# A change to a kernel

A Trainium2 kernel in raw Bass. Each change is traced through the code before it is run; then its result is given, and at the end why.

## The inputs

From the reference program:

~~~python
D_MODEL = 1024
BATCH = 1
SEQ = 256
DEPTH = 2
N_A = DEPTH // 2
N_B = DEPTH - N_A
HEAD_DIM = 64
N_MIX_HEADS = 12
N_KV_GROUPS = 2
HEADS_PER_GROUP = N_MIX_HEADS // N_KV_GROUPS
N_MEM_HEADS = 4
N_MEM = 256
L_CMP = 32
CMP_STRIDE = 16
CMP_HIDDEN = 256
L_SEL = 64
TOP_N = 16
WINDOW = 512
Q_BLOCK = 128
D_FF = 2816
CONV_WIDTH = 3
ROPE_THETA = 10000.0
EPS = 1e-6
NEG = -1e30
FORCE_BONUS = 1e4
MIX_W = N_MIX_HEADS * HEAD_DIM
MEM_W = N_MEM_HEADS * HEAD_DIM
BRANCH_KV_W = 6 * N_KV_GROUPS * HEAD_DIM
GATE_W = 3 * N_MIX_HEADS
A_IN = MIX_W + BRANCH_KV_W + GATE_W + MEM_W
B_IN = MIX_W + MEM_W
SHARED_W = 2 * MIX_W + N_MIX_HEADS
GRID_W = 64
CTX_LEN = 256
N_MIXERS = 3
NORM_EPS = 1e-6
N_MOD = 6
MLA_HEADS = 8
MLA_Q_LORA = 512
MLA_KV_LORA = 256
MLA_NOPE = 128
MLA_ROPE = 64
MLA_V = 128
CONV_DIM = D_MODEL
GQA_HEADS = 16
GQA_KV_HEADS = 8
GQA_HEAD_DIM = 128
MOE_GROUPS = 4
MOE_EXPERTS_PER_GROUP = 8
MOE_EXPERTS = MOE_GROUPS * MOE_EXPERTS_PER_GROUP
MOE_TOP_K = 2
MOE_FF = 512
def setup_inputs(seed=0):
    out = dict(first_inputs(seed))
    for name, value in second_inputs(seed + 1).items():
        if name != "x":
            out[name + "_2"] = value
    return out
def setup_inputs(seed=0):
    import zlib
    import numpy as np
    out = dict(_drawn_inputs(seed))
    spreads = {}
    factors = {'attn_norm': 3.7,
     'mem_norm': 8.0,
     'conv_b': 3.093,
     'a_gate_b': 8.0,
     'a_cmp_b1': 8.0,
     'a_cmp_b2': 4.691,
     'kv_norm': 3.705,
     'b_fgate': 32.208,
     'mla_g_q_2': 8.0,
     'mla_g_kv_2': 4.776,
     'moe_b_group_2': 20.368,
     'moe_b_expert_2': 10.257,
     'norm_ffn_g_2': 3.324}
    for name, (base, spread) in spreads.items():
        noise = np.random.default_rng([zlib.crc32(name.encode()), seed]).standard_normal(out[name].shape)
        drawn = base * np.exp(spread * noise) if base else spread * noise
        out[name] = __import__('jax').numpy.asarray(drawn.astype(out[name].dtype))
    for name, factor in factors.items():
        out[name] = (out[name] * factor).astype(out[name].dtype)
    return out
~~~

## The kernel

This version passes the check below. Parts that the changes do not touch are left out, as marked.

~~~python
from contextlib import ExitStack
import numpy as np
import concourse.bass as bass
from concourse import mybir
D = 1024
S = 256
L_CTX = 256
P = 128
KT = D // P
TC = S // P
EPS = 1e-6
DEPTH = 2
HD = 64
NH = 12
NG = 2
# ... lines 16 to 24 left out
L_CMP, CMP_STRIDE, CMP_HID = 32, 16, 256
# ... lines 26 to 28 left out
D_FF = 2816
FT = D_FF // P
TAPS = 3
SCALE_A = HD ** -0.5
NEG = -1e30
# ... lines 34 to 39 left out
E = G * EPG
FF = 512
SLOTS, WIDE = 32, 3
ROWS = SLOTS * WIDE
FFK = FF // P
BPE = 3
# ... lines 46 to 48 left out
BW = 512
# ... lines 50 to 52 left out
NB = n_blocks(2 * S)
ROUNDS = NB // WIDE
FAR = 4096.0
# ... lines 56 to 89 left out
def shape_constants():
# ... lines 91 to 97 left out
    causal = np.where(t_ <= s_, 0.0, -NEG).astype(f)
# ... lines 99 to 104 left out
    end = (np.arange(N_CMP) * CMP_STRIDE + L_CMP - 1)
# ... lines 106 to 121 left out
    at = np.arange(n) // N_CMP * (S // CMP_STRIDE) + np.arange(n) % N_CMP
    c["fold"] = (s_ % (P // 4) == at[None, :]).astype(f)
    c["iota"] = np.tile(np.arange(P, dtype=f), (P, 1))
    e = np.arange(E)
    r = np.zeros((P, 4, E), f)
    r[:E, 0] = e[:, None] < e[None, :]
    r[:, 1] = WIDE * e // 2
    r[np.arange(E - 1), 2, e[1:]] = 1.0
    r[E - 1, 2, E - 1] = 2 * NB
    r[:E, 3, 0] = (e + 1) % BPE - e % BPE
# ... lines 132 to 144 stand in the diff
    fp32, bf16, i32 = mybir.dt.float32, mybir.dt.bfloat16, mybir.dt.int32
    ALU = mybir.AluOpType
    ACT = mybir.ActivationFunctionType
    AX = mybir.AxisListType
    ctx = ExitStack()
    with ctx:
        def sb(name, shape, dt=fp32):
            return ctx.enter_context(nc.sbuf_tensor(name, shape, dt))
# ... lines 153 to 158 left out
        c_res = sb("c_res", [P, TC, D])
        hT = sb("hT", [P, KT, 4 * P])
        const = {n: sb("c_" + n, [P, w]) for n, w in CONST_W.items()}
# ... lines 162 to 172 left out
        ps = ctx.enter_context(nc.psum_tensor("ps", [P, BANKS, BW], fp32))
        y_rows = [nc.dram_tensor(f"y_rows{l}", [ROUNDS * ROWS, D], fp32, kind="Internal").ap() for l in range(DEPTH)]
        def area(lo, *shape, parts=P):
            n = int(np.prod(shape))
            assert lo + n <= WORK, (lo, shape)
            v = work[0:parts, lo:lo + n]
            names = "abcd"[:len(shape)]
            if len(shape) == 1:
                return v
            return v.rearrange(f"p ({' '.join(names)}) -> p {' '.join(names)}", **dict(zip(names, shape)))
        class Signal:
            def __init__(self, name):
                self.sem = ctx.enter_context(nc.semaphore(name))
# ... lines 186 to 194 left out
            def at(self, k):
                return k + self.base
        slot_full = [ctx.enter_context(nc.semaphore(f"slot_full{i}")) for i in range(9)]
        tail_full = [ctx.enter_context(nc.semaphore(f"tail_full{i}")) for i in range(9)]
        chunk_used = ctx.enter_context(nc.semaphore("chunk_used"))
        const_loaded = ctx.enter_context(nc.semaphore("const_loaded"))
        first_loaded = ctx.enter_context(nc.semaphore("first_loaded"))
        ident_loaded = ctx.enter_context(nc.semaphore("ident_loaded"))
        head_loaded = ctx.enter_context(nc.semaphore("head_loaded"))
        x_loaded = [ctx.enter_context(nc.semaphore(f"x_loaded{c}")) for c in range(TC)]
# ... lines 205 to 211 stand in the diff
            "dcum_pe", "dcum_act", "dcum_dve", "ctx_turned", "xf_done", "zdiag_done", "z_ready", "z_copied", "x_scaled", "x_turned",
            "ckv_ready", "ckv_copied", "cq_ready", "cq_copied", "cq_turn_ready", "cq_turned", "q_squared",
            "ckv_turn_ready", "ckv_turned", "kpe_roped", "kpe_turn_ready", "kpe_turned", "qp_ready", "qp_copied_a",
# ... lines 215 to 237 stand in the diff
            for name in names:
                for s in st[name].values():
# ... lines 240 to 242 left out
        xh = area(XH, 2, D)
        part_sums = area(XH, 4, D // 32)
# ... lines 245 to 323 left out
        cz = area(9732, 2, S)
# ... lines 325 to 330 stand in the diff
        xeT = hflat[:, 0:KT * ROWS].rearrange("p (k n) -> p k n", k=KT)
        onehot = hflat[:, 768:768 + TC * ROWS].rearrange("p (t r) -> p t r", t=TC)
        rel = hflat[:, 960:960 + 2 * TC * ROUNDS].rearrange("p (q b) -> p q b", q=2 * TC)
        hmT = hflat[:, 1024:1024 + FFK * ROWS].rearrange("p (k n) -> p k n", k=FFK)
# ... lines 335 to 339 left out
        zeros = area(6144, D)
        gb2 = hflat[:, 2560:2560 + D].rearrange("p (a d) -> p a d", a=1)
        fN = area(16384, TC, D)
        y01 = [fN, area(0, 2, D)]
        diag2 = area(15136, KT, P)
        tab_i = area(18560, 4, NB, parts=1).bitcast(i32)
# ... lines 346 to 351 stand in the diff
        lg, ae, ee, sc, eq = (area(RB + 80 * i, R_, EPG) for i in range(5))
# ... lines 353 to 360 left out
        nb_i = area(RB + 1064, P).bitcast(i32)
# ... lines 362 to 388 left out
        def nsa_units():
            units = []
            for c in range(TC):
                for h in range(NH):
# ... lines 393 to 399 left out
                    if h % HPG == HPG - 1:
                        streams = []
                        for par in range(2):
                            rows = [(projA[:, t, KV0 + (3 + 2 * b) * NG * HD + g * HD:][:, 0:HD],
# ... lines 404 to 478 left out
        st = {}
        def norm_stage(name, T, width=D, same_rows=False):
# ... lines 481 to 493 left out
        def ffn_stage(name, loads=1):
# ... lines 495 to 497 left out
            st["mod_" + name] = Stage(mod_landed_0=16 * (passes // 2), mod_landed_1=16 * (passes // 2), mod_used=passes,
                                      mod_ready=passes // 4, mod_copied=passes // 4, mod_summed=passes // 4,
                                      mod_done=passes // 4)
        def gate_stage(name, streams):
            st[name] = Stage(gate_diags=streams, gate_ready=2 * streams, gate_copied=2 * streams)
        def expert_stages(T, tag):
            nb = ROUNDS
            st["ent" + tag] = Stage(squares_done=2 * T, rvar_done=T, rstd_done=T, rstd_ready=T, turn_ready=2 * T,
                                    turned_a=2 * T, zdiag_done=1, z_ready=2, z_copied=2)
            st["route" + tag] = Stage(aux_loaded=64, route_pe=7, route_dve=7, route_act=1)
            st["moe" + tag] = Stage(
# ... lines 509 to 527 stand in the diff
        st["wo0"] = Stage(banks_ready=2 * TC, dve_evac=2 * TC)
        raw_stage("normF0", 2 * TC, diag=1)
        ffn_stage("ffn0")
# ... lines 531 to 535 left out
        st["dcum"] = Stage(aux_loaded=16, dcum_act=2, dcum_pe=1, dcum_dve=4)
        evac_stage("headsB", 56 // 4)
        attn_stage("fgt")
        st["ctxN"] = Stage(squares_done=2 * TC, rvar_done=1, rstd_done=1, rstd_ready=1, rows_scaled=TC)
# ... lines 540 to 578 left out
            def at(i):
                w, c = i // T, i % T
                return t[:, c, lo[w]:lo[w] + widths[w]], ps[:, i % BANKS, 0:widths[w]], 1.0
# ... lines 582 to 589 left out
        def heads_out(rows, scaled, order=None, banks=None):
            def at(i):
                g, bank = (order[i], banks[i]) if order else (i, i % BANKS)
                n = rows[g]
                return (headsT[0:n, 4 * g:4 * g + 4, :], ps[0:n, bank, :].rearrange("p (a b) -> p a b", a=4),
                        -SCALE_A if g in scaled else 1.0)
# ... lines 596 to 615 left out
        def _(sp):
            for c in range(TC):
                sp.dma_start(x_res[:, c, :], dram["x"][c * P:(c + 1) * P, :]).then_inc(x_loaded[c], 16)
            def load(n):
                if MOE_AT[0] <= n < MOE_AT[0] + RING:
                    done = st["moe0"]["quarter_done"]
                    sp.wait_ge(done.sem, done.at(12 * (ROUNDS - 1) + 4 * (n % BPE + 1)))
# ... lines 623 to 627 left out
                if name == "cmp":
                    sp.dma_start(ring[HD:P, n % RING, 0:w], dram["dense"][RUN[n] + 1, 0:HD, 0:w])                        .then_inc(st["cmp1"][f"upper_landed_{n - first_of('cmp')}"].sem, 16)
# ... lines 630 to 725 left out
        def _(pe):
# ... lines 727 to 739 left out
                ins = nc.tensor.transpose(out, rows, const["ident"][0:k, 0:k])
# ... lines 741 to 798 left out
                pe.wait_ge(s["diag_done"].sem, s["diag_done"].end)
                nc.tensor.matmul(ps[:, bank, 0:n], const["ones"][:], d, start=True, stop=True)\
# ... lines 801 to 856 left out
                    pe.wait_ge(s["out_done"].sem, s["out_done"].at(group + 1))
# ... lines 858 to 877 left out
                        pe.wait_ge(s["out_done"].sem, s["out_done"].at(g))
# ... lines 879 to 927 left out
            def ffn(name, norm_name, beside=None):
# ... lines 929 to 961 left out
                        ins = nc.tensor.matmul(ps[32 * q:32 * q + 32, 3, :], const["ones"][:, 0:32], mod_acc[i % 2][:, q, :],
                                               start=True, stop=True)
# ... lines 964 to 969 left out
                        ins = nc.tensor.transpose(ps[:, 2, t * P:(t + 1) * P], mod_sum[:, t * P:(t + 1) * P], const["ident"][:])
                    ins.then_inc(ms["mod_summed"].sem, 1)
                rel = owed[0]
# ... lines 973 to 988 left out
            def row_pair(name, j, bank):
                s = st[name]
                d = row_diag[int(name[-1])][j]
                pe.wait_ge(s["gate_diags"].sem, s["gate_diags"].at(j + 1))
                for h in range(2):
                    mm(ps[:, bank + h, :], const["ones"][:], d[:, 4 * h:4 * h + 4, :], True, True, s["gate_ready"].sem)
            def entry(o_name, lhs, tag, w=None, begun=0, done=None):
# ... lines 996 to 1022 left out
                mm(ps[:, 3, 0:G + E], const["ones"][:], swS, True, True, r["route_pe"].sem)
# ... lines 1024 to 1034 left out
                for h in range(2):
                    cols = slice(h * BW, (h + 1) * BW)
                    mm(ps[:, 4 + h, :], zdiag, fN[:, 1, cols], True, False)
                    mm(ps[:, 4 + h, :], const["ident"][:], rowS[:, cols], False, True, e["z_ready"].sem)
            def route(name):
# ... lines 1040 to 1052 left out
                mm(ps[:, 3, E:2 * E], nbT[0:E, :], const["ones"][0:E, 0:E], True, True, s["route_pe"].sem)
                pe.wait_ge(g2["gate_diags"].sem, g2["gate_diags"].end)
                pe.wait_ge(e["turned_a"].sem, e["turned_a"].end)
                for h in range(2):
                    mm(ps[:, 7 - h, :], const["ones"][:], diag2[:, 4 * h:4 * h + 4, :], True, True, g2["gate_ready"].sem)
# ... lines 1058 to 1062 left out
            def experts(name, T):
# ... lines 1064 to 1075 left out
                def rows_T(b):
                    pe.wait_ge(s["rows_copied_a"].sem, s["rows_copied_a"].at(b + 1))
                    pe.wait_ge(s["rows_copied_v"].sem, s["rows_copied_v"].at(b + 1))
                    for h in range(2):
                        for k in range(4):
                            rows = xe[0:ROWS, :].rearrange("t (p k) -> t k p", k=KT)[:, 4 * h + k, :]
# ... lines 1082 to 1084 left out
                def turn_last():
                    m = st["comb" + name[-1]]
                    pe.wait_ge(m["weights_picked"].sem, m["weights_picked"].end)
                    for t in range(T):
                        tr(ps[0:ROWS, 0, t * P:(t + 1) * P], onehot_w[:, 0, t, :], m["last_turned"].sem if t == T - 1 else None)
# ... lines 1090 to 1101 left out
                def turn(b, first=False, more=True):
                    here = pe.value_load(tab_i[0:1, 0, bass.ds(b * WIDE, 1)], min_val=0, max_val=BPE - 1)
                    pe.wait_ge(s["xT_done"].sem, s["xT_done"].at(b * 2 + 2))
                    if not first:
                        pe.wait_ge(s["hidden_done"].sem, s["hidden_done"].at(b))
# ... lines 1107 to 1116 left out
                    for h in range(2):
                        if h == 0:
                            pe.wait_ge(s["hidden_done"].sem, s["hidden_done"].at(b + 1))
                        for k in range(2):
                            rows = hm[0:ROWS, :].rearrange("t (p k) -> t k p", k=FFK)[:, 2 * h + k, :]
# ... lines 1122 to 1127 stand in the diff
                        if k == 2 and more:
                            rows_T(b + 1)
                        both_copied(b, 8 + k)
                        if k % 2 == 0:
                            pe.wait_ge(s["hT_done"].sem, s["hT_done"].at(b * 2 + (k // 2 + 1)))
                        for h in range(2):
                            ins = product(5 + h, hmT, here, 2, k, k, D, h * BW, k == 0, k == FFK - 1)
                        ins.then_inc(done.sem, 1)
                rows_of(0, first=True)
# ... lines 1137 to 1142 stand in the diff
                m = st["comb" + name[-1]]
                pe.wait_ge(m["y_fetched_1"].sem, m["y_fetched_1"].end)
                for h in range(2):
                    mm(ps[:, 2 + h, :], diag_w, y01[1][:, 1, h * BW:(h + 1) * BW], True, False)
                pe.wait_ge(m["hot_ready"].sem, m["hot_ready"].end)
                for c in range(T):
                    for h in range(2):
                        if c == 0:
                            pe.wait_ge(m["last_ready"].sem, m["last_ready"].at(h + 1))
                        mm(ps[:, 2 * c + h, :], hot[0:ROWS, c, :], ym[0:ROWS, h * BW:(h + 1) * BW], c == 0, True,
                           m["last_spread"].sem)
# ... lines 1154 to 1170 left out
            rows_gemm("projA", lhs, TC, a_cols[1:2], first=2)
            pe.wait_ge(s["turned_v"].sem, s["turned_v"].end)
            rows_gemm("projA", lhs, TC, a_cols[2:3], first=4)
            s, e = st["cmp1"], st["projA"]
            for name in ("act_evac", "dve_evac"):
                pe.wait_ge(e[name].sem, e[name].at(2))
            for kind in range(2):
                for c in range(TC):
# ... lines 1179 to 1185 stand in the diff
                pe.wait_ge(upper.sem, upper.end)
                w = take().rearrange("p (j n) -> p j n", n=CMP_HID)
                u = headsT[:, B_CK + 4 * kind:B_CK + 4 * kind + 4, :].rearrange("p a (m b) -> p (a m) b", b=CMP_STRIDE)
                for j in range(CMP_STRIDE):
                    q = (j % 4) * (P // 4)
                    mm(ps[q:q + CMP_COLS, 2 + kind, 0:CMP_HID], u[:, 0:CMP_COLS, j], w[:, j, :],
                       j < 4, j >= 12, s["hid_ready"].sem if j == CMP_STRIDE - 1 else None)
                used()
            def fold_quarters():
                for kind in range(2):
                    pe.wait_ge(s["hid_copied"].sem, s["hid_copied"].at(kind + 1))
                    for t in range(2):
                        mm(ps[:, 4 + kind, t * (P // 4):t * (P // 4) + NG * N_CMP], cmp_sum[:, kind, t * P:(t + 1) * P], fold, True, True,
                           s["fold_ready"].sem if t == 1 else None)
            rows_gemm("mem0", lambda k, c: hT[:, k, S + c * P:S + (c + 1) * P], TC, [BW], between=fold_quarters)
            pe.wait_ge(e["dve_evac"].sem, e["dve_evac"].end)
            pe.wait_ge(s["gelu_done"].sem, s["gelu_done"].end)
# ... lines 1203 to 1405 left out
            out_done = st["mla"]["out_done"]
            def moe(o_name, lhs, tag, *begun):
# ... lines 1408 to 1448 left out
        def _(act):
            for name in FIRST:
                act.dma_start({**const, **small}[name][:], dram[name])\
                    .then_inc(ident_loaded if name == "ident" else first_loaded, 16)
# ... lines 1453 to 1488 left out
            def attention(name, beside={}):
                s, units = st[name], ATT[name]
                n = len(units)
                for i in range(n + LAG + 1):
# ... lines 1493 to 1506 left out
                    if u >= 0 and units[u]["out"] is not None:
# ... lines 1508 to 1512 left out
                        nc.scalar.copy(dst, src).then_inc(s["out_done"].sem, 1)
# ... lines 1514 to 1520 left out
                    for step in beside.get(i, ()):
                        step()
# ... lines 1523 to 1528 stand in the diff
                        if i:
# ... lines 1530 to 1536 left out
            def row_pair(name, j, bank):
                s = st[name]
                row = (gate_row[int(name[-1])], rowG, rowS)[j]
                for h in range(2):
                    act.wait_ge(s["gate_ready"].sem, s["gate_ready"].at(2 * j + h + 1))
                    nc.scalar.copy(row[:, h * BW:(h + 1) * BW], ps[:, bank + h, :]).then_inc(s["gate_copied"].sem, 1)
            def experts(name, T):
# ... lines 1544 to 1550 left out
                def silu(b):
                    act.wait_ge(done.sem, done.at(b * 12 + 4))
                    if b:
                        act.wait_ge(s["hidden_done"].sem, s["hidden_done"].at(b))
                    nc.scalar.activation(sgm[0:ROWS, :], ps[0:ROWS, 2, :], ACT.Silu).then_inc(s["gate_silu"].sem, 1)
                def third(b):
                    return act.value_load(tab_i[0:1, 0, b * WIDE + 2:b * WIDE + 3], min_val=0, max_val=BPE - 1)
                def copy(b, there, j):
# ... lines 1559 to 1561 left out
                    if b or j >= 2:
                        act.wait_ge(done.sem, done.at(b * 12 + j - 1))
# ... lines 1564 to 1573 stand in the diff
                after(act, "route" + name[-1])
                there = third(0)
                copy(0, there, 0)
                row_half(0)
                copy(0, there, 1)
# ... lines 1579 to 1589 stand in the diff
                    for j in range(6, 10):
                        copy(b, there, j)
                    here = there
                    if b + 1 < ROUNDS:
# ... lines 1594 to 1597 left out
                    if b + 1 < ROUNDS:
# ... lines 1599 to 1618 left out
            def route(tag):
# ... lines 1620 to 1627 left out
                for h in range(2):
                    act.wait_ge(g2["gate_ready"].sem, g2["gate_ready"].at(h + 1))
                    nc.scalar.copy(gb2[:, 0, h * BW:(h + 1) * BW], ps[:, 7 - h, :]).then_inc(g2["gate_copied"].sem, 1)
# ... lines 1631 to 1651 left out
            for kind in range(2):
                act.wait_ge(s["fold_ready"].sem, s["fold_ready"].at(kind + 1))
# ... lines 1654 to 1656 left out
                ins.then_inc(s["gelu_done"].sem, 1)
# ... lines 1658 to 1699 left out
            squares_after(st["ffn0"]["dve_evac"], "normA1", by_tile)
# ... lines 1701 to 1782 left out
            def moe(o_name, tag):
# ... lines 1784 to 1816 left out
        def _(v):
            tt, ts, stt = nc.vector.tensor_tensor, nc.vector.tensor_scalar, nc.vector.scalar_tensor_tensor
# ... lines 1819 to 1864 left out
            def residual_turned(name, norm_name, gain):
# ... lines 1866 to 1879 left out
                ins.then_inc(t_["diag_done"].sem, 1)
# ... lines 1881 to 1904 left out
            def closing_norm(name):
# ... lines 1906 to 1912 left out
                stt(x_res[:, 1, :], x_res[:, 1, :], rstd_x[:, 1:2], fg_row, mult, mult).then_inc(s["rows_scaled"].sem, 1)
# ... lines 1914 to 1990 left out
            def ffn(name, norm_name, beside=None):
# ... lines 1992 to 1995 left out
                ccols = small["ccol"][:].rearrange("p (k s) -> p k s", s=2)
# ... lines 1997 to 2003 stand in the diff
                token_scale = rstdB.unsqueeze(1).broadcast_to([P, 2, S])
# ... lines 2005 to 2010 left out
                def conv(t, par):
# ... lines 2012 to 2014 left out
                    w = lambda tap, f: convw[:, tap, t + f * FT:t + f * FT + 1]
# ... lines 2016 to 2068 left out
            def row_diags(name, layer):
# ... lines 2070 to 2073 left out
                for d, cols in zip(row_diag[layer], (mod[:, layer, 2 * KT:3 * KT, 0], gsm[:], mod[:, layer, 3 * KT:4 * KT, 0])):
                    tt(d, const["ident"][:].unsqueeze(1).broadcast_to([P, KT, P]),
                       cols.unsqueeze(2).broadcast_to([P, KT, P]), mult).then_inc(s["gate_diags"].sem, 1)
            def entry(o_name, layer):
# ... lines 2078 to 2080 left out
                v.wait_ge(g1["gate_copied"].sem, g1["gate_copied"].end)
                tt(diag2, const["ident"][:].unsqueeze(1).broadcast_to([P, KT, P]),
                   mod[:, layer, 5 * KT:6 * KT, 0].unsqueeze(2).broadcast_to([P, KT, P]), mult).then_inc(g2["gate_diags"].sem, 1)
# ... lines 2084 to 2086 left out
                nc.vector.tensor_reduce(swS, swK.rearrange("p k n -> p n k"), AX.X, add).then_inc(r["route_dve"].sem, 1)
# ... lines 2088 to 2114 left out
                ts(zdiag, const["ident"][:], rstd_x[:, 1:2], None, mult).then_inc(e["zdiag_done"].sem, 1)
            def root_of(e, c, out):
# ... lines 2117 to 2120 left out
                stt(out, rvar[:, 0:1], 1.5, out, add, mult).then_inc(e["rstd_ready"].sem, 1)
                v.wait_ge(e["rstd_ready"].sem, e["rstd_ready"].at(c + 1))
            def route(tag):
# ... lines 2124 to 2126 left out
                iota = lambda u, n: const["iota"][:, 0:n].unsqueeze(1).broadcast_to([P, u, n])
                red = lambda out, src, op: nc.vector.tensor_reduce(out, src, AX.X, op)
                step = s["route_dve"].sem
# ... lines 2130 to 2137 left out
                tt(ae, lg, wide(top, EPG), sub).then_inc(step, 1)
# ... lines 2139 to 2159 left out
                tt(M_all, flat(0), flat(1), add).then_inc(step, 1)
# ... lines 2161 to 2171 left out
                ts(nbT[0:E, :], nb_i[0:E, :], 1.0, None, ALU.max).then_inc(step, 1)
# ... lines 2173 to 2184 left out
                ts(past[0:E, :], const["iota"][0:E, 0:NB], pend[0:E, :], None, ALU.is_ge).then_inc(step, 1)
                before = ps[:, 1, 0:TC * E].rearrange("p (t n) -> p t n", t=TC)
# ... lines 2187 to 2200 left out
                nc.vector.tensor_copy(tab_i, ps[0:1, 5, 0:256].rearrange("p (a b) -> p a b", a=4)[:, :, 0:NB])\
                    .then_inc(step, 1)
            def row_half(s, b):
                v.wait_ge(s["rows_ready"].sem, s["rows_ready"].at(b * 2 + 2))
                nc.vector.tensor_copy(xe[0:ROWS, BW:D], ps[0:ROWS, 1, :]).then_inc(s["rows_copied_v"].sem, 1)
# ... lines 2206 to 2209 left out
            def second_pick(s, b):
                for t in range(TC):
                    v.wait_ge(s["pick_step"].sem, s["pick_step"].at(b * TC + (t + 1)))
                    stt(onehot[:, t, :], const["iota"][:, 0:ROWS], rel[:, TC + t, b:b + 1], onehot[:, t, :],
                        ALU.is_equal, add).then_inc(s["pick_ready"].sem, 1)
            def experts(name, T):
# ... lines 2216 to 2223 left out
                def landed(kind, loads):
                    for q in range(2):
                        before = landed_at(last_dense(n0, BPE * q + kind), layer) + (16 if q == 0 else 0)
                        v.wait_ge(slot_full[BPE * q + kind], loads[q] + before)
                    v.wait_ge(slot_full[BPE * 2 + kind], loads[2] + (16 + 16 * (E // BPE) * layer))
                def copy(b, there, loads, j, first):
# ... lines 2230 to 2236 left out
                    if j >= 2 or not first:
                        v.wait_ge(done.sem, done.at(b * 12 + (j - 1)))
                    lo = kind * CH + quarter * QW
                    ts(side[:, 0, quarter % 2, :], experts3[:, bass.ds(there, 1), lo:lo + QW].rearrange("p a n -> p (a n)"),
                       1.0, None, mult).then_inc(s["side1_copied"].sem, 1)
                def rows_out(b):
                    v.wait_ge(done.sem, done.at(b * 12 + 12))
                    if b:
# ... lines 2245 to 2250 stand in the diff
                    return v.value_load(tab_i[0:1, 1 + q, b * WIDE + 2:b * WIDE + 3], min_val=0, max_val=16 * E)
                def turn(b, there, loads):
                    first, last, following = b == 0, b == ROUNDS - 1, (None, None)
                    for j in range(8):
                        copy(b, there, loads, j, first)
                        if j == 1 and first:
                            row_half(s, 0)
                        if j == 1 and not first:
# ... lines 2259 to 2261 left out
                            first_pick(s, b + 1)
                        if j == 4 and not last:
# ... lines 2264 to 2272 stand in the diff
                        then, ahead = second(b + 1), [loads_of(b + 1, 0)]
                    for h in range(2):
                        v.wait_ge(s["hT_ready"].sem, s["hT_ready"].at(b * 2 + (h + 1)))
                        nc.vector.tensor_copy(hmT[:, 2 * h:2 * h + 2, :],
                                              ps[:, 4 + 3 * h, 0:2 * ROWS].rearrange("p (a b) -> p a b", a=2))\
                            .then_inc(s["hT_done"].sem, 1)
                    if not last:
# ... lines 2280 to 2285 stand in the diff
                            add_rows(0, j - 10)
                    return following
                def add_rows(c, k):
                    if k == 0:
                        v.wait_ge(m[f"y_fetched_{c}"].sem, m[f"y_fetched_{c}"].end)
                    link(v, stt(lat(c), y01[c][:, k, :], tok_w[:, k * T + c:k * T + c + 1], lat(c), mult, add))
# ... lines 2292 to 2308 left out
                nc.vector.tensor_copy(hot[0:ROWS, :, :], ps[0:ROWS, 0, 0:T * P].rearrange("p (c n) -> p c n", c=T))\
                    .then_inc(m["hot_ready"].sem, 1)
# ... lines 2311 to 2313 left out
                v.wait_ge(s["y_stored"].sem, s["y_stored"].end)
                for h in range(2):
# ... lines 2316 to 2318 left out
                    tt(ym[0:ROWS, cols], ps[0:ROWS, 5 + h, :], gb2[0:ROWS, 0, cols], mult).then_inc(m["last_ready"].sem, 1)
                add_rows(1, 0)
                for i, (out, c, h) in enumerate(parts):
                    v.wait_ge(m["last_spread"].sem, m["last_spread"].at(i + 1))
                    tt(out, out, ps[:, 2 * c + h, :], add).then_inc(m["combined"].sem, 1)
# ... lines 2324 to 2338 left out
            s = st["ropeA"]
            v.wait_ge(e["act_evac"].sem, e["act_evac"].at(2))
# ... lines 2341 to 2347 stand in the diff
                link(v, rope(q[:, :, 0, :], q[:, :, 1, :], cs(0), cs(1),
                             [rtmp4[:, i, :].rearrange("p (h x) -> p h x", h=NH) for i in range(4)]))
            evac("projA", 3 * TC, 2 * TC)
            for kind in range(2):
                v.wait_ge(cmp1["win_ready"].sem, cmp1["win_ready"].at(kind + 1))
# ... lines 2353 to 2362 left out
                ins.then_inc(cmp1["win_done"].sem, 1)
# ... lines 2364 to 2378 left out
            for kind in range(2):
                v.wait_ge(cmp1["hid_ready"].sem, cmp1["hid_ready"].at(kind + 1))
                nc.vector.tensor_copy(cmp_sum[:, kind, :], ps[:, 2 + kind, 0:CMP_HID])\
                    .then_inc(cmp1["hid_copied"].sem, 1)
# ... lines 2383 to 2455 left out
            stt(logf, logf, 0.0, sgf, ALU.min, sub).then_inc(s["dcum_dve"].sem, 1)
# ... lines 2457 to 2480 left out
            ins.then_inc(s["diag_done"].sem, 1)
            v.wait_ge(s["scales_copied"].sem, s["scales_copied"].end)
            v.wait_ge(s["turn_ready"].sem, s["turn_ready"].end)
            for j in range(4):
                tt(hT[:, 2 * j:2 * j + 2, S:2 * S], ps[:, j, :].rearrange("p (a b) -> p a b", a=2),
                   rstdB.unsqueeze(1).broadcast_to([P, 2, S]), mult).then_inc(s["x_scaled"].sem, 1)
# ... lines 2487 to 2498 left out
            def cq_turn(c):
                v.wait_ge(s["cq_turn_ready"].sem, s["cq_turn_ready"].at(c + 1))
                tt(cqT[:, :, c * P:(c + 1) * P], ps[:, 2 + c, :].rearrange("p (a b) -> p a b", a=4),
                   small["g_q"][:].unsqueeze(2).broadcast_to([P, 4, P]), mult).then_inc(s["cq_turned"].sem, 1)
            def ckv_turn(i, a, bank):
                v.wait_ge(s["ckv_turn_ready"].sem, s["ckv_turn_ready"].at(i + 1))
                tt(ckvT[:, :, a, :], ps[:, bank, :].rearrange("p (k n) -> p k n", k=2),
                   small["g_kv"][:].unsqueeze(2).broadcast_to([P, 2, S]), mult).then_inc(s["ckv_turned"].sem, 1)
# ... lines 2507 to 2517 left out
            ins.then_inc(q["diag_done"].sem, 1)
# ... lines 2519 to 2547 left out
            ins.then_inc(q["diag_done"].sem, 1)
            e = st["normQ"]["scales_copied"]
            v.wait_ge(e.sem, e.end)
            for i in range(4):
                v.wait_ge(u["qn_ready"].sem, u["qn_ready"].at(i + 1))
                tt(qnT[:, 2 * i:2 * i + 2, :], ps[:, QN_BANKS[i], :].rearrange("p (a b) -> p a b", a=2),
                   rqB.unsqueeze(1).broadcast_to([P, 2, S]), mult).then_inc(u["qn_scaled"].sem, 1)
# ... lines 2555 to 2569 left out
            def moe(o_name, layer):
# ... lines 2571 to 2583 left out
            ins.then_inc(s["diag_done"].sem, 1)
            v.wait_ge(s["scales_copied"].sem, s["scales_copied"].end)
            v.wait_ge(s["turn_ready"].sem, s["turn_ready"].end)
            for j in range(4):
                tt(hT[:, 2 * j:2 * j + 2, 0:S], ps[:, 4 + j, :].rearrange("p (a b) -> p a b", a=2),
                   rstdB.unsqueeze(1).broadcast_to([P, 2, S]), mult).then_inc(s["x_scaled"].sem, 1)
# ... lines 2590 to 2604 left out
            moe("conv_o", 1)
            closing_norm("final")
        @block.gpsimd
        def _(pool):
            for name, dst in CONST_DST(const, small, dict(
# ... lines 2610 to 2613 left out
                pool.dma_start(pos2[a * HD:(a + 1) * HD, :, :], dram["posT"][:, :, :]).then_inc(const_loaded, 16)
            def aux(name, pairs):
# ... lines 2616 to 2621 stand in the diff
                pool.wait_ge(s["y_stored"].sem, s["y_stored"].end)
                pool.wait_ge(s["xT_ready"].sem, s["xT_ready"].end)
                for c in range(TC):
                    if c:
                        pool.wait_ge(s["quarter_done"].sem, s["quarter_done"].at(12 * (ROUNDS - 1) + 4))
                    for k in range(2):
                        q = k * TC + c
                        nc.gpsimd.indirect_dma_start(
                            out=y01[c][:, k, :], out_offset=None, in_=y_rows[layer][:, :],
                            in_offset=bass.IndirectOffsetOnAxis(ap=row_i[:, q:q + 1], axis=0),
                            bounds_check=ROUNDS * ROWS - 1, oob_is_err=False).then_inc(m[f"y_fetched_{c}"].sem, 16)
# ... lines 2633 to 2642 left out
                    mod_load(layer, j)
            after(pool, "nsa")
# ... lines 2645 to 2656 stand in the diff
            after(pool, "fgt")
            mod_load(1, 0)
# ... lines 2659 to 2661 left out
            def moe(before, tag, layer):
                after(pool, before)
                aux("route" + tag, [(wr, dram["w_route"][layer]), (bg_r, dram["b_group"][layer]),
# ... lines 2665 to 2677 stand in the diff
    out = [(n, const[n][:]) for n in CONSTS if n not in FIRST] + [(n, small[n][:]) for n in SMALL_W if n not in FIRST]
    return out + [(n, extra[n]) for n in extra]
# ... lines 2680 to 2684 left out
def row(vec):
    return np.broadcast_to(vec.reshape(1, -1), (P, vec.size))
# ... lines 2687 to 2776 left out
~~~

## The check

Each version is built for the chip and then run in the instruction-level simulator with its race detector on. The run must end, and the outputs must be finite and agree with the reference within bounds. A version can fail by a data race, a semaphore race, a deadlock, NaN or inf, wrong values, a read of memory that it has not written, or a refusal by the build. The simulator fills memory that was never written with NaN and refuses most reads of bytes that still belong to an earlier tile.

## Change 1, to the kernel above

~~~diff
--- before.py
+++ after.py
@@ -132,13 +132,13 @@
     for q in range(BPE):
         r[:E, 3, 1 + q] = 16.0 * ((e + 1) % BPE == q)
     c["router"] = r
-    c["tokid"] = (np.arange(4)[None, :] * P + np.arange(P)[:, None] - FAR).astype(f)
+    c["slotid"] = (np.arange(ROUNDS)[None, :] * ROWS + np.arange(P)[:, None] + FAR).astype(f)
     sel = np.zeros((P, NH, P), f)
     for h in range(NH):
         sel[h, h, :] = 1.0
     c["sel"] = sel.reshape(P, -1)
     return c
-CONST_W = {"ident": P, "ones": P, "before": P, "causal": 2 * P, "axial": 128, "iota": P, "tokid": 4}
+CONST_W = {"ident": P, "ones": P, "before": P, "causal": 2 * P, "axial": 128, "iota": P, "slotid": ROUNDS}
 SMALL_W = {"gcols": KT * 7, "modg": KT * 4, "g_q": QL // P, "g_kv": KVL // P, "ccol": KT * 2, "conv3": KT * TAPS,
            "b_fgate": NH, "quarters": 2}
 def two_blocks(nc, dram, out_x):
@@ -205,7 +205,6 @@
         mem_loaded = ctx.enter_context(nc.semaphore("mem_loaded"))
         ctx_loaded = ctx.enter_context(nc.semaphore("ctx_loaded"))
         stored = ctx.enter_context(nc.semaphore("stored"))
-        act_step = ctx.enter_context(nc.semaphore("act_step"))
         dve_step = ctx.enter_context(nc.semaphore("dve_step"))
         K = {n: Signal(n) for n in (
             "squares_done", "gain_applied", "first_scaled", "rstd_ready", "turn_ready", "turned_a", "turned_v", "scales_ready", "scales_copied",
@@ -215,23 +214,19 @@
             "qp_copied_v", "q_roped", "qp_turn_ready", "qp_turned_a", "qp_turned_v", "qn_ready", "qn_scaled",
             "uk_ready", "uk_scaled", "uv_ready", "uv_scaled", "squares_summed", "rvar_done", "rstd_done", "rows_scaled", "banks_ready", "act_evac", "dve_evac",
             "scores_ready", "max_done", "exp_done", "probs_done", "probsT_ready", "probsT_done_a", "probsT_done_v", "out_ready",
-            "out_done", "upper_landed_0", "upper_landed_1", "win_ready", "win_done", "cmp_zeroed", "hid_ready", "hid_copied", "fold_ready", "gelu_done",
+            "out_done", "upper_landed_0", "upper_landed_1", "win_ready", "win_done", "zeroed", "hid_ready", "hid_copied", "fold_ready", "gelu_done",
             "kc_ready", "kc_done", "cmp_ready", "cmp_sub", "cmp_exp", "cmp_probs", "cmpT_ready", "cmpT_done",
             "up_ready", "up_copied", "conv_step", "conv_a", "conv_b", "silu_done", "gated", "aux_loaded",
             "pick_step", "pick_ready", "rows_ready", "rows_copied_a", "rows_copied_v", "weights_picked", "last_turned", "xT_ready", "xT_done", "side1_copied", "side2_copied", "half_landed", "quarter_done",
-            "gate_silu", "hidden_done", "hT_ready", "hT_done", "y_ready", "y_stored",
+            "gate_silu", "hidden_done", "hT_ready", "hT_done", "slots_counted", "slots_listed", "y_ready", "y_stored",
             "route_pe", "route_dve", "route_act", "y_fetched_0", "y_fetched_1", "hot_ready", "last_ready",
-            "last_spread", "combined", "gate_diags", "gate_ready", "gate_copied", "zeros_ready", "rows_zeroed", "diag_done",
+            "last_spread", "combined", "gate_diags", "gate_ready", "gate_copied", "rows_zeroed", "diag_done",
             "mod_landed_0", "mod_landed_1", "mod_used", "mod_ready", "mod_copied", "mod_summed", "mod_done")}
         chain = {"dve": 0, "act": 0}
         def link(v, ins):
             chain["dve"] += 1
             ins.then_inc(dve_step, 1)
             v.wait_ge(dve_step, chain["dve"])
-        def linka(a, ins):
-            chain["act"] += 1
-            ins.then_inc(act_step, 1)
-            a.wait_ge(act_step, chain["act"])
         def Stage(**counts):
             return {n: K[n].span(k) for n, k in counts.items()}
         def after(eng, *names):
@@ -325,6 +320,9 @@
         fg_row = area(4096, D)
         early_root = area(10240, 1)
         ym = c_res[:, 1, :]
+        in_slot = ym[:, 0:2 * TC * ROWS].rearrange("p (i r) -> p i r", i=2 * TC)
+        in_round, of_round = (ym[:, a:a + 2 * TC * ROUNDS].rearrange("p (i b) -> p i b", i=2 * TC) for a in (BW, BW + P))
+        slot_no = ym[:, BW + 2 * P:BW + 2 * P + 2 * TC]
         xe = c_res[:, 0, :]
         onehot_w = c_res[:, 0, 0:2 * TC * ROWS].rearrange("p (k t r) -> p k t r", k=2, t=TC)
         hflat = hT[:].rearrange("p k n -> p (k n)")
@@ -346,6 +344,7 @@
         need_i = area(18752, E, parts=1).bitcast(i32)
         tok_w = area(18784, 2 * TC)
         row_i = area(18788, 2 * TC).bitcast(i32)
+        slot_i = area(18920, ROUNDS).bitcast(i32)
         RB = 3 * CH
         U_ = TC * G
         R_ = TC + U_
@@ -509,19 +508,19 @@
                 pick_step=T * nb, pick_ready=T * nb, rows_ready=2 * nb,
                 rows_copied_a=nb, rows_copied_v=nb, xT_ready=2 * nb, xT_done=2 * nb, side1_copied=12 * nb, side2_copied=12 * nb,
                 half_landed=6 * nb, quarter_done=12 * nb,
-                gate_silu=nb, hidden_done=nb, hT_ready=2 * nb, hT_done=2 * nb, y_ready=nb - 1, y_stored=16 * (nb - 1))
+                gate_silu=nb, hidden_done=nb, hT_ready=2 * nb, hT_done=2 * nb, hot_ready=1, slots_counted=1, slots_listed=1, y_ready=nb - 1, y_stored=16 * (nb - 1))
             gate_stage("g2_" + tag, T // TC)
             st["comb" + tag] = Stage(weights_picked=1, last_turned=1, y_fetched_0=32, y_fetched_1=32, hot_ready=1, last_ready=2, last_spread=2 * T,
                                      combined=2 * T)
         st["mod"] = Stage(route_act=1)
-        st["zero"] = Stage(zeros_ready=1, rows_zeroed=16 * DEPTH)
         raw_stage("normA0", 2 * TC)
         evac_stage("projA", -(-A_IN // BW) * TC)
         raw_stage("normM0", 2 * TC)
         st["ropeA"] = Stage(dve_evac=2, act_evac=1)
         evac_stage("mem0", TC)
         evac_stage("headsA", 28 // 4)
-        st["cmp1"] = Stage(upper_landed_0=16, upper_landed_1=16, win_ready=2, win_done=2, cmp_zeroed=1, hid_ready=2, hid_copied=2, fold_ready=2, gelu_done=2)
+        st["cmp1"] = Stage(upper_landed_0=16, upper_landed_1=16, win_ready=2, win_done=2, zeroed=1, hid_ready=2, hid_copied=2, fold_ready=2, gelu_done=2)
+        st["zero"] = Stage(zeroed=1, rows_zeroed=16 * DEPTH)
         st["cmp2"] = Stage(kc_ready=4, kc_done=4)
         st["cmpatt"] = Stage(cmp_ready=1, cmp_sub=TC, cmp_exp=TC, cmp_probs=TC, cmpT_ready=3 * TC, cmpT_done=3 * TC)
         attn_stage("nsa")
@@ -1122,6 +1121,12 @@
                             ins = nc.tensor.transpose(ps[:, 4 + 3 * h, k * ROWS:(k + 1) * ROWS], rows,
                                                       const["ident"][0:ROWS, 0:ROWS])
                         ins.then_inc(s["hT_ready"].sem, 1)
+                    if first:
+                        pe.wait_ge(s["hot_ready"].sem, s["hot_ready"].end)
+                        for i in range(2 * T):
+                            ins = nc.tensor.matmul(ps[0:ROWS, 2, 0:ROUNDS], in_slot[:, i, :], in_round[:, i, :],
+                                                   start=i == 0, stop=i == 2 * T - 1)
+                        ins.then_inc(s["slots_counted"].sem, 1)
                     if not first:
                         pe.wait_ge(s["y_ready"].sem, s["y_ready"].at(b))
                     for k in range(FFK):
@@ -1137,6 +1142,7 @@
                 rows_T(0)
                 after(pe, "ent" + name[-1], "route" + name[-1], "g2_" + name[-1])
                 turn(0, first=True)
+                pe.wait_ge(s["slots_listed"].sem, s["slots_listed"].end)
                 with pe.Fori(1, ROUNDS - 1) as b:
                     turn(b)
                 turn(ROUNDS - 1, more=False)
@@ -1179,7 +1185,7 @@
                     tr(ps[:, kind, c * P:(c + 1) * P], col(projA, c, KV0 + kind * NG * HD),
                        s["win_ready"].sem if c else None)
             rows_gemm("projA", lhs, TC, a_cols[3:], first=6)
-            pe.wait_ge(s["cmp_zeroed"].sem, s["cmp_zeroed"].end)
+            pe.wait_ge(s["zeroed"].sem, s["zeroed"].end)
             for kind in range(2):
                 pe.wait_ge(s["win_done"].sem, s["win_done"].at(kind + 1))
                 upper = s[f"upper_landed_{kind}"]
@@ -1523,6 +1529,13 @@
             def ffn(name):
                 s, ms = st[name], st["mod_" + name]
                 for t in range(FT):
+                    if t == FT * 2 // 3 and name == "ffn0":
+                        z = st["zero"]
+                        act.wait_ge(z["zeroed"].sem, z["zeroed"].end)
+                        for l in range(DEPTH):
+                            act.dma_start(y_rows[l].rearrange("(b p) d -> p b d", p=ROWS),
+                                          zeros[0:ROWS, :].unsqueeze(1).broadcast_to([ROWS, ROUNDS, D]))\
+                                .then_inc(z["rows_zeroed"].sem, 16)
                     i = mod_group(int(name[-1]), t)
                     if i is not None:
                         act.wait_ge(ms["mod_ready"].sem, ms["mod_ready"].at(i + 1))
@@ -1564,10 +1577,6 @@
                     lo = kind * CH + quarter * QW
                     nc.scalar.copy(side[:, 1, quarter % 2, :], experts3[:, bass.ds(there, 1), lo:lo + QW]
                                    .rearrange("p a n -> p (a n)")).then_inc(s["side2_copied"].sem, 1)
-                rows = y_rows[int(name[-1])]
-                def store(b):
-                    act.wait_ge(s["y_ready"].sem, s["y_ready"].at(b + 1))
-                    act.dma_start(rows[b * ROWS:(b + 1) * ROWS, :], ym[0:ROWS, :]).then_inc(s["y_stored"].sem, 16)
                 def row_half(b):
                     act.wait_ge(s["rows_ready"].sem, s["rows_ready"].at(b * 2 + 1))
                     nc.scalar.copy(xe[0:ROWS, 0:BW], ps[0:ROWS, 0, :]).then_inc(s["rows_copied_a"].sem, 1)
@@ -1579,11 +1588,7 @@
                 rows_T(0)
                 for b in range(ROUNDS):
                     copy(b, there, 2)
-                    if b == ROUNDS - 1:
-                        store(b - 1)
                     copy(b, there, 3)
-                    if 0 < b < ROUNDS - 1:
-                        store(b - 1)
                     for j in range(4, 6):
                         copy(b, there, j)
                     silu(b)
@@ -1997,7 +2002,7 @@
                 after(v, "mod")
                 v.wait_ge(s["aux_loaded"].sem, s["aux_loaded"].end)
                 if name == "ffn0":
-                    nc.vector.memset(zeros, 0.0).then_inc(st["zero"]["zeros_ready"].sem, 1)
+                    nc.vector.memset(zeros, 0.0).then_inc(st["zero"]["zeroed"].sem, 1)
                 nc.vector.memset(U[:, :, 0, 0:2], 0.0)
                 link(v, nc.vector.memset(U[:, :, 1, 0:2], 0.0))
                 v.wait_ge(t_["scales_copied"].sem, t_["scales_copied"].end)
@@ -2245,6 +2250,17 @@
                         v.wait_ge(s["y_stored"].sem, s["y_stored"].at(b * 16))
                     tt(ym[0:ROWS, :], ps[0:ROWS, 5:7, :].rearrange("p a b -> p (a b)"), gb2[0:ROWS, 0, :], mult)\
                         .then_inc(s["y_ready"].sem, 1)
+                def split_slots(step):
+                    if step == 0:
+                        link(v, ts(in_round, rel, 0.0, None, ALU.is_ge))
+                        stt(in_round, rel, float(ROWS), in_round, ALU.is_lt, mult)
+                    if step == 1:
+                        link(v, tt(of_round, in_round, rel, mult))
+                        nc.vector.tensor_reduce(slot_no, of_round, AX.X, add)
+                    for i in (2 * step - 4, 2 * step - 3) if step > 1 else ():
+                        ins = ts(in_slot[:, i, :], const["iota"][:, 0:ROWS], slot_no[:, i:i + 1], None, ALU.is_equal)
+                    if step == 3:
+                        ins.then_inc(s["hot_ready"].sem, 1)
                 def second(b):
                     return v.value_load(tab_i[0:1, 0, b * WIDE + 1:b * WIDE + 2], min_val=0, max_val=BPE - 1)
                 def loads_of(b, q):
@@ -2264,9 +2280,13 @@
                             second_pick(s, b + 1)
                         if j == 4 and last:
                             last_picks()
+                        if first and j >= 5:
+                            split_slots(j - 5)
                     v.wait_ge(s["gate_silu"].sem, s["gate_silu"].at(b + 1))
                     v.wait_ge(done.sem, done.at(b * 12 + 8))
                     tt(hm[0:ROWS, :], sgm[0:ROWS, :], ps[0:ROWS, 3, :], mult).then_inc(s["hidden_done"].sem, 1)
+                    if first:
+                        split_slots(3)
                     for j in range(8, 10):
                         copy(b, there, loads, j, first)
                     if not last:
@@ -2280,6 +2300,10 @@
                         row_half(s, b + 1)
                         ahead += [loads_of(b + 1, q) for q in range(1, BPE)]
                         following = then, ahead
+                    if first:
+                        v.wait_ge(s["slots_counted"].sem, s["slots_counted"].end)
+                        stt(slot_i[0:ROWS, :], ps[0:ROWS, 2, 0:ROUNDS], -FAR, const["slotid"][0:ROWS, :], mult, add)\
+                            .then_inc(s["slots_listed"].sem, 1)
                     for j in range(10, 12):
                         copy(b, there, loads, j, first)
                         if last:
@@ -2341,7 +2365,7 @@
             v.wait_ge(e["dve_evac"].sem, e["dve_evac"].at(2))
             cmp1 = st["cmp1"]
             nc.vector.memset(headsT[HD:P, B_CK + 1:B_CK + 8:2, P - CMP_STRIDE:P], 0.0)
-            nc.vector.memset(ps[:, 2:4, 0:CMP_HID], 0.0).then_inc(cmp1["cmp_zeroed"].sem, 1)
+            nc.vector.memset(ps[:, 2:4, 0:CMP_HID], 0.0).then_inc(cmp1["zeroed"].sem, 1)
             for c in range(TC):
                 q = projA[:, c, 0:MIX_W].rearrange("p (h f x) -> p h f x", h=NH, f=2)
                 cs = lambda i: ropeT[:, c, i, :].unsqueeze(1).broadcast_to([P, NH, 32])
@@ -2616,6 +2640,15 @@
                 s = st[name]
                 for dst, src in pairs:
                     pool.dma_start(dst, src).then_inc(s["aux_loaded"].sem, 16)
+            def stores(layer):
+                s = st["moe" + str(layer)]
+                pool.wait_ge(s["slots_listed"].sem, s["slots_listed"].end)
+                for b in range(ROUNDS - 1):
+                    pool.wait_ge(s["y_ready"].sem, s["y_ready"].at(b + 1))
+                    nc.gpsimd.indirect_dma_start(
+                        out=y_rows[layer][:, :], out_offset=bass.IndirectOffsetOnAxis(ap=slot_i[0:ROWS, b:b + 1], axis=0),
+                        in_=ym[0:ROWS, :], in_offset=None, bounds_check=ROUNDS * ROWS - 1, oob_is_err=False)\
+                        .then_inc(s["y_stored"].sem, 16)
             def fetch(layer):
                 tag = str(layer)
                 s, m = st["moe" + tag], st["comb" + tag]
@@ -2645,12 +2678,6 @@
             mod_load(0, 0)
             after(pool, "wo0")
             aux("ffn0", [(convw, dram["convw"][0])])
-            s = st["zero"]
-            pool.wait_ge(s["zeros_ready"].sem, s["zeros_ready"].end)
-            for l in range(DEPTH):
-                pool.dma_start(y_rows[l][(ROUNDS - 1) * ROWS:ROUNDS * ROWS, :], zeros[0:ROWS, :])\
-                    .then_inc(s["rows_zeroed"].sem, 16)
-            pool.wait_ge(s["rows_zeroed"].sem, s["rows_zeroed"].end)
             mod_loads(0, "normF0")
             after(pool, "shared")
             aux("dcum", [(upto, dram["upto"])])
@@ -2665,13 +2692,14 @@
                                     (be_r, dram["b_expert"][layer]), (rt, dram["router"])])
                 r = st["route" + tag]
                 pool.wait_ge(r["route_dve"].sem, r["route_dve"].end)
+                stores(layer)
                 fetch(layer)
             moe("mla", "0", 0)
             moe("moe0", "1", 1)
             d = st["moe1"]["quarter_done"]
             pool.wait_ge(d.sem, d.at(12 * (ROUNDS - 1) + 8))
             aux("final", [(fg_row, dram["final_g"])])
-CONSTS = ("ident", "ones", "before", "causal", "axial", "iota", "tokid")
+CONSTS = ("ident", "ones", "before", "causal", "axial", "iota", "slotid")
 FIRST = ("ident", "gcols")
 CONST_LOADS = len(CONSTS) + len(SMALL_W) + 12 - len(FIRST)
 def CONST_DST(const, small, extra):
~~~

### Trace

1. The hunks in order.
 - Constants: `tokid` [P,4] becomes `slotid` [P,ROUNDS].
 - `act_step` and `linka` go. In K, `cmp_zeroed` and `zeros_ready` merge into `zeroed`; `slots_counted` and `slots_listed` are new.
 - New views `in_slot`, `in_round`, `of_round`, `slot_no` lie in `ym`; `slot_i` is at work column 18920.
 - Stages: `moe` gains `hot_ready`, `slots_counted`, `slots_listed`; `zero` moves behind `cmp1`.
 - PE: four matmuls into bank 2 in the first turn, a wait on `slots_listed`, and a renamed wait on `zeroed`.
 - ACT: zeroing DMAs inside `ffn0` at `t == FT * 2 // 3`; the plain `store` is removed.
 - DVE: memsets signal `zeroed`; `split_slots` and the write of `slot_i` are new.
 - Pool: `stores` scatters `ym` into `y_rows`; the old zeroing and its wait on `rows_zeroed` are removed.

2. Constants. `np.arange(ROUNDS)[None, :] * ROWS + np.arange(P)[:, None] + FAR` gives [P,ROUNDS], matching `CONST_W`. CONSTS keeps its length, so the load count is unchanged. No printed line still uses `tokid` or `linka`.

3. Is the merged `zeroed` counted in the right order? Spans are given in Stage order: `cmp1` takes value 1, then `zero` takes 2. DVE increments in `cmp1` (the PSUM memset) and later in `ffn0`. PE waits for 1, ACT for 2. Both increments come from DVE in program order. This closes.

4. Is `hot_ready` shared safely? The moe span gives 1, the comb span 2, and for the second layer 3 and 4. `split_slots(3)` raises it once per layer, and the copy into `hot` raises it once later. PE waits in the same order. Closed.

5. Layout in `ym`. `in_slot` takes 2*2*96 = 384 columns below 512. `rel` occupies 960 up to the start of `hmT` at 1024, so 2*TC*ROUNDS is at most 64 columns. `in_round` at 512, `of_round` at 640 and `slot_no` at 768 (4 columns) do not overlap. `rows_out(0)` overwrites `ym` only after DVE has waited on `slots_counted`, which the last reading matmul raises. Closed.

6. Values. `in_round` is 1 where 0 <= rel < 96. The masked sum in `slot_no` is the row inside the one round of that pair. The four matmuls have lhsT [128,96], rhs [128,ROUNDS], with start on i=0 and stop on i=3; they count the pairs in each row and round. `slot_i = count * -4096 + slotid`: a used row gives b*96+p, and an unused row gives that plus 4096, beyond `bounds_check=ROUNDS * ROWS - 1`, hence is skipped. Valid indices are unique. The values are right.

7. Is bank 2 free? PE has passed `hidden_done.at(1)` for the transposes; DVE raises that after `gate_silu`, so ACT's read of bank 2 is over. The next gate product is in `turn(1)`, and PE first waits on `slots_listed`. `rows_T(1)` lies between, and its output bank is in left-out lines. The printed lines show no conflict.

8. Deadlock? DVE raises `hot_ready` after `hidden_done` and before copies 8 and 9; PE needs only that for the counting. PE's `rows_T(1)` needs `row_half(s, b+1)`, which DVE issues before its `slots_counted` wait. PE raised `slots_counted` before product k=0. `slots_listed` precedes copies 10 and 11 on DVE, which PE needs for k=2 and 3. Pool stores b=0..ROUNDS-2, exactly `y_ready=nb - 1`, each giving 16, and `rows_out` waits `y_stored.at(b * 16)`. No cycle.

9. DVE chains in `split_slots`. Step 0 links the first `ts`; the `stt` that finishes `in_round` has no signal. Step 1 reads `in_round` after copy 6. Step 2 reads `slot_no`, written by an unsignalled reduce, after copy 7. Does a wait cover them? Copy 6 waits `done.at(5)` and copy 7 waits `done.at(6)`; those rest on earlier copies, not on the `stt` or the reduce. The Trainium skill's VectorE page says that one intervening DVE op removes the stale read, and each pair has one copy between. On the chip this closes; a detector that asks for a semaphore could still object. A possible weakness only.

10. Is the scatter legal and its input ordered? Pool waits `slots_listed` for `slot_i` and `y_ready.at(b + 1)` for `ym`. An offset AP [96,1] and `in_` [96,D] fit. `slot_i` ends at 18920+ROUNDS; whether another area lies there is in left-out lines.

11. The zeroing. The old Pool code issued its DMAs, then `pool.wait_ge(s["rows_zeroed"].sem, s["rows_zeroed"].end)`, before `mod_loads(0, "normF0")`. That ordered the writes of `y_rows` before every later Pool access. The new ACT code does `.then_inc(z["rows_zeroed"].sem, 16)` at t = 22*2//3 = 14 and goes on. Where is that count awaited now? `stores` waits `slots_listed` and `y_ready`; `fetch` waits `y_stored`, `xT_ready` and `quarter_done`; none of them is `rows_zeroed`. `moe` does `after(pool, before)` with "mla" or "moe0", and `route_dve`; none of these stages holds `rows_zeroed`, which lives only in `st["zero"]`. No printed `after` names "zero".

12. Does another path order it? The DMA runs on ACT's queue and the scatter on Pool's. The Trainium skill's DMA page says nothing orders two DMAs except the completion semaphore, even on the same queue. ACT's later increments show only that the DMA was issued. So the zero write to `y_rows[0]` and the first scatter into it (rows 0..95 in round 0) are unordered writes to the same DRAM bytes. The gather in `fetch` from the last ROWS rows is an unordered read too.

13. The source has the same gap. The DMA reads `zeros = area(6144, D)`, part of `work`. It moves 2*ROUNDS*96 rows of 4 KiB, far more than the old two blocks, and starts two thirds through `ffn0`. Any later stage that reuses columns 6144..7167 would overwrite a source still being read. `fg_row` at 4096 ends at 5119 and does not touch it. Other users of these columns are left out, but the old immediate Pool wait, followed by the mod loads that other engines await, ordered them indirectly; that link is gone.

14. Could a left-out line wait on "zero"? One in another engine, reaching `y_ready`, would close the race. The old code blocked Pool on the spot, which suggests that this was the only wait. The printed lines show none.

15. Weighing. Steps 2 to 8 and 10 show no fault in counts, values or slots. Step 9 is a possible objection. Steps 11 to 13 are a missing ordering on every schedule, unless a hidden wait exists: `rows_zeroed` is raised and never awaited, while its DMA writes the rows that the scatter and the gather use. The forecast is a data race on `y_rows` or on the `zeros` source.

Verdict before the run: it fails with a data race (chance of passing: 25 in 100).

### Result

The version failed with a data race.

~~~text
RaceCondition: Single-core race (core 0)
READ(c_res) without proper synchronization with prior op WRITE(c_res) which is DVE instruction #1361, but this READ is only synchronized with DVE instructions through #1360.
Prior Instruction I-13825 : DVE TensorScalarPtr wait:S[dve_step]>=396 out=[dt.float32@c_res_set+1536:[[2048, 128], [1, 64]]] in=[dt.float32@hT_set+960:[[4096, 128], [1, 64]], 96, dt.float32@c_res_set+1536:[[2048, 128], [1, 64]]] op0=AluOpType.is_lt reverse0=False op1=AluOpType.mult reverse1=False apply_transpose=False is_tensor_scalar_addr=False is_scalar_tensor_tensor=True is_tensor_tensor_scan=False negate_second_output=False 
Current Instruction I-13838 : DVE TensorTensor out=[dt.float32@c_res_set+1664:[[2048, 128], [1, 64]]] in=[dt.float32@c_res_set+1536:[[2048, 128], [1, 64]], dt.float32@hT_set+960:[[4096, 128], [1, 64]]] op=AluOpType.mult  update:S[dve_step]++1
~~~

## Trying a fix

Step 9 found this pair and called it a possible weakness. DVE #1361 is the unlinked `stt` that finishes `in_round`; the `tt` into `of_round` reads it, synchronized through 1360 only. `slot_no`'s reduce has the same slip. Both writers need completion waits, which `link` supplies.

~~~diff
--- before.py
+++ after.py
@@ -2254,8 +2254,8 @@
                     if step == 0:
                         link(v, ts(in_round, rel, 0.0, None, ALU.is_ge))
-                        stt(in_round, rel, float(ROWS), in_round, ALU.is_lt, mult)
+                        link(v, stt(in_round, rel, float(ROWS), in_round, ALU.is_lt, mult))
                     if step == 1:
                         link(v, tt(of_round, in_round, rel, mult))
-                        nc.vector.tensor_reduce(slot_no, of_round, AX.X, add)
+                        link(v, nc.vector.tensor_reduce(slot_no, of_round, AX.X, add))
                     for i in (2 * step - 4, 2 * step - 3) if step > 1 else ():
                         ins = ts(in_slot[:, i, :], const["iota"][:, 0:ROWS], slot_no[:, i:i + 1], None, ALU.is_equal)
~~~

Each `link` makes DVE wait for its own `dve_step` increment before the next read, so `in_round` and `slot_no` are complete; no other engine is involved, so no new cycle arises. The four `in_slot` writes have `hot_ready` on the last. The remaining risk is `rows_zeroed`, which no printed line awaits: a race on `y_rows` may follow. A left-out wait is likely, since the run reached the expert rounds without a race on `zeros`. Chance of passing: 77 in 100.

The patched version passed the check.

The run confirms that the two `link` calls clear the check; it was not run on a chip. The patch cures the fault with real completion waits. The second `link` was not tested alone. The forecast's "A left-out wait is likely" is a guess at left-out lines; the pass does not show which line awaits `rows_zeroed`.

## Why change 1 failed

Rule, from the message: a DVE read of an earlier DVE write, with no explicit drain between them, needs a wait that shows the completion of that write or of a later DVE compute instruction. Before the change these lines held no such pair: `split_slots` is new. Its other dependent steps, such as `link(v, tt(of_round, in_round, rel, mult))`, already had the wait, except the reduce into `slot_no`.

On a chip, the Trainium skill's VectorE page says that the DRAIN after every DVE op does not make such a read safe, but that one intervening DVE op removed the stale read in its measurements. `copy` 6 and `copy` 7 issue such a `ts`, so harm is unlikely and mainly the checker objects; these shapes were not run on a chip.

The trace in hindsight. Right outcome, ranked on a wrong cause. Step 9 found both unsignalled writes and the reads after them, then put them aside: "A possible weakness only" is false, since this is the reported failure. Step 15's "Step 9 is a possible objection" ranks it too low. Step 9's "On the chip this closes" says too much, since these shapes were not run on a chip.

Steps 11 to 13, and step 15's "a missing ordering on every schedule", rested on left-out lines. The patched version keeps the ACT zeroing and the scatter unchanged and passed, so the simulator found no race on `y_rows` or `zeros`. Step 15's forecast, "a data race on `y_rows` or on the `zeros` source", is false: the race was on `in_round`, in `c_res`. Which unseen wait orders them stays open, and nothing is settled for a chip.

The pass also leaves no simulator objection to step 7's bank 2 or step 10's `slot_i`.

To carry over. When a change adds a chain of Vector instructions, list each write that a later Vector instruction reads and check that an explicit drain stands between them or that the reader waits, directly or through another engine's increment that follows it, on a semaphore raised by that write or by a later Vector compute instruction; an unrelated Vector copy between them does not by itself satisfy this checker.
